# A change to a kernel

A Trainium2 kernel in raw Bass. Each change is traced through the code before it is run; then its result is given, and at the end why.

## The inputs

From the reference program:

~~~python
D_MODEL = 2048
BATCH = 1
SEQ = 128
DEPTH = 1
DEC_BATCH = 1
DEC_SEQ = 256
PAST_LEN = 128
GRID_W = 64
MIX_W = D_MODEL
ML_HEADS = 4
ML_W = MIX_W // 2
ML_DH = ML_W // ML_HEADS
SSM_W = MIX_W - ML_W
SSM_P = 64
SSM_HEADS = SSM_W // SSM_P
SSM_N = 128
SSM_G = 2
SSM_R = SSM_HEADS // SSM_G
CONV_K = 5
CONV_CH = SSM_W + 2 * SSM_G * SSM_N
D_FF = 256 * ((8 * D_MODEL // 3 + 255) // 256)
CHUNK = 128
N_MOD = 9
EPS = 1e-6
COL_SIZES = (ML_W, ML_W, ML_W, ML_W, 2 * ML_HEADS, 2 * ML_HEADS, SSM_W, CONV_CH, 2 * SSM_HEADS)
COL_SPLITS = tuple(sum(COL_SIZES[:i + 1]) for i in range(len(COL_SIZES) - 1))
IN_W = sum(COL_SIZES)
kernel_name = "hybrid_mlstm_ssd_diffusion_step"
_drawn_inputs = setup_inputs
def setup_inputs(seed: int = 0) -> dict:
    key = jax.random.key(seed)
    ks = jax.random.split(key, 26)
    nrm = lambda k, shape, s: jax.random.normal(k, shape, jnp.float32) * s
    dt0 = jnp.exp(jax.random.uniform(ks[13], (DEPTH, 2, SSM_HEADS), jnp.float32, np.log(1e-3), np.log(1e-1)))
    gate_bias = nrm(ks[12], (DEPTH, 2, 2, ML_HEADS), 0.1)
    gate_bias = gate_bias.at[:, 1].add(jnp.linspace(3.0, 6.0, ML_HEADS, dtype=jnp.float32))
    return {
        'x_prompt': nrm(ks[0], (BATCH, SEQ, D_MODEL), 1.0),
        'x_sample': nrm(ks[1], (DEC_BATCH, DEC_SEQ, D_MODEL), 1.0),
        'state_mlstm_C': nrm(ks[2], (DEC_BATCH, DEPTH, 2, ML_HEADS, ML_DH, ML_DH), 0.5),
        'state_mlstm_n': nrm(ks[3], (DEC_BATCH, DEPTH, 2, ML_HEADS, ML_DH), 0.5),
        'state_mlstm_m': nrm(ks[4], (DEC_BATCH, DEPTH, 2, ML_HEADS), 1.0),
        'state_ssm': nrm(ks[5], (DEC_BATCH, DEPTH, 2, SSM_HEADS, SSM_P, SSM_N), 0.5),
        'c': nrm(ks[6], (DEC_BATCH, D_MODEL), 1.0),
        'c_ctx': nrm(ks[7], (D_MODEL,), 1.0),
        'w_ada': nrm(ks[8], (DEPTH, D_MODEL, N_MOD * D_MODEL), D_MODEL ** -0.5),
        'b_ada': nrm(ks[9], (DEPTH, N_MOD * D_MODEL), 0.02),
        'norm_g': 1.0 + nrm(ks[10], (DEPTH, 6, D_MODEL), 0.05),
        'w_in': nrm(ks[11], (DEPTH, D_MODEL, IN_W), D_MODEL ** -0.5),
        'gate_bias': gate_bias,
        'dt_bias': dt0 + jnp.log(-jnp.expm1(-dt0)),
        'a_log': jnp.log(jax.random.uniform(ks[14], (DEPTH, 2, SSM_HEADS), jnp.float32, 1.0, 16.0)),
        'd_skip': 1.0 + nrm(ks[15], (DEPTH, SSM_HEADS), 0.1),
        'conv_w': nrm(ks[16], (DEPTH, CONV_K, CONV_CH), CONV_K ** -0.5),
        'conv_b': nrm(ks[17], (DEPTH, CONV_CH), 0.02),
        'ml_norm_g': 1.0 + nrm(ks[18], (DEPTH, ML_W), 0.05),
        'ssm_norm_g': 1.0 + nrm(ks[19], (DEPTH, SSM_W), 0.05),
        'w_out': nrm(ks[20], (DEPTH, MIX_W, D_MODEL), MIX_W ** -0.5),
        'ffn_w_gate': nrm(ks[21], (DEPTH, 2, D_MODEL, D_FF), D_MODEL ** -0.5),
        'ffn_w_up': nrm(ks[22], (DEPTH, 2, D_MODEL, D_FF), D_MODEL ** -0.5),
        'ffn_w_down': nrm(ks[23], (DEPTH, 2, D_FF, D_MODEL), D_FF ** -0.5),
    }
def setup_inputs(seed=0):
    import zlib
    import numpy as np
    out = dict(_drawn_inputs(seed))
    spreads = {}
    factors = {}
    for name, (base, spread) in spreads.items():
        noise = np.random.default_rng([zlib.crc32(name.encode()), seed]).standard_normal(out[name].shape)
        drawn = base * np.exp(spread * noise) if base else spread * noise
        out[name] = __import__('jax').numpy.asarray(drawn.astype(out[name].dtype))
    for name, factor in factors.items():
        out[name] = (out[name] * factor).astype(out[name].dtype)
    return out
~~~

## The kernel

This version passes the check below. Parts that the changes do not touch are left out, as marked.

~~~python
from contextlib import ExitStack
import concourse.bass as bass
from concourse import mybir
ALU = mybir.AluOpType
ACT = mybir.ActivationFunctionType
F32 = mybir.dt.float32
F32R = mybir.dt.float32r
P = 128
D = 2048
KT = D // P
TOK_P, TOK_S = 128, 256
TOK = TOK_P + TOK_S
NCH = TOK // P
GROUPS = ((0, TOK_P), (TOK_P, TOK))
D_FF = 256 * ((8 * D // 3 + 255) // 256)
# ... lines 16 to 34 left out
XBC_T = (SSM_W + 2 * SSM_G * SSM_N) // P
PK, PC = 4, 256
PW = PK * PC
NR, NS, AHEAD = 8, 4, 3
U = KT // PK
FFN_IT = D_FF // 512
# ... lines 41 to 49 stand in the diff
UNIT_MIX = UNIT_LOOP + 4 * (FFN_IT - 1)
UNIT_LATE = UNIT_MIX + ADA_PASS + ADA_MIX
# ... lines 52 to 58 stand in the diff
    main, ada = list(main), list(ada)
    assert body.count("m") == len(main) and body.count("a") == len(ada)
    return [(ada if kind == "a" else main).pop(0) for kind in body]
def ada_units(n, strips=None):
    return [("a" if strips is None or k < strips else "b", k, q) for k in range(n) for q in range(U)]
def ffn_pieces(n, part):
    if part == "tail":
        return [("d", 0, q) for q in range(DOWN)]
    main = [(kind, s, q) for kind, s in (("g", 0), ("d", 0), ("u", 0), ("g", 1), ("u", 1)) for q in range(DOWN if kind == "d" else U)]
    if part == "first":
        main = [(kind, 0, q) for q in range(0 if n else U - 1, U) for kind in "gu"] + main[-2 * U if n else -U - 1:]
    if n == 0:
        return spread(main, ada_units(ADA_LEAD, 0) if part == "first" else ada_units(4, 0), LEAD_BODY if part == "first" else LOOP_BODY)
    return spread(main, ada_units(2, 0), EARLY_BODY) if part == "early" else main
def sum_events(n, part):
    events, done = {}, 0
    if n == 0 and part == "loop":
# ... lines 76 to 83 stand in the diff
    return {m: events[m] for m in events if m < done}
WIDE = [(0, 4, 0), (4, 4, 8), (8, 2, 4), (10, 2, 12), (12, 2, 6), (14, 2, 14)]
# ... lines 86 to 93 stand in the diff
    START_ORDER += [("a", v, q)] + [piece for at_, piece in zip(MAIN_EXEC, GROUP_PIECES) if at_ == n]
START_AT = {piece: p for p, piece in enumerate(START_PIECES)}
N_START = len(GROUP_PIECES)
MIX_ADA = [("a", ADA_PASS + k, q) for k in range(ADA_MIX) for q in range(U)]
GATE_PIECES = spread([("x", n, q) for q in range(U) for n in (-1, 0)] + [("x", n, q) for n in range(1, XBC_T // 2) for q in range(U)], MIX_ADA, U * "m" + ADA_MIX * U * "am" + (XBC_T // 2 - ADA_MIX) * U * "m")
PASS_PIECES = [("a", 0, q) for q in range(4 * ADA_PASS)]
GATE_ORDER = PASS_PIECES + GATE_PIECES
GATE_PIECES = GATE_PIECES[:AHEAD] + PASS_PIECES + GATE_PIECES[AHEAD:]
MIX_UNITS = [("z", t, range(U)) for t in range(4)] + [("o", t, range(U)) for t in range(4)]
MIX_UNITS += [(col, h, range(U)) for h in range(HEADS) for col in "qkv"]
# ... lines 104 to 108 left out
SLOTS = [(kind, t, q, u, q == parts[0], q == parts[-1]) for u, (kind, t, parts) in enumerate(MIX_UNITS) for q in parts]
# ... lines 110 to 113 left out
SLOT_PIECES = [slot[:3] for slot in SLOTS]
_PHASES = [[k for k, _, _ in part] for part in (
    START_PIECES, ffn_pieces(0, "first"), (FFN_IT - 1) * ffn_pieces(0, "loop"), ffn_pieces(0, "tail"), GATE_PIECES, SLOT_PIECES,
    ffn_pieces(1, "first"), 4 * ffn_pieces(1, "early"), (FFN_IT - 5) * ffn_pieces(1, "loop"), ffn_pieces(1, "tail"))]
FFN1, LOOP1, TAIL1, P_GATES, P_MIX, FFN2, EARLY2, LOOP2, TAIL2, TOTAL = [
    sum(len(x) for x in _PHASES[:n + 1]) for n in range(len(_PHASES))]
P_PART = [{"first": FFN1, "loop": LOOP1}, {"first": FFN2, "early": EARLY2, "loop": LOOP2}]
GATE_STEPS = [(P_GATES + j, *piece) for j, piece in enumerate(GATE_PIECES)]
KINDS = [k for part in _PHASES for k in part]
MAIN = [p for p, k in enumerate(KINDS) if k not in "ab"]
M_OF = {p: m for m, p in enumerate(MAIN)}
# ... lines 125 to 132 left out
for n, piece in enumerate(START_ORDER):
    N_PE[START_AT[piece]] = n + 1
for n, piece in enumerate(GATE_ORDER):
    N_PE[P_GATES + GATE_PIECES.index(piece)] = N_PE[P_GATES - 1] + n + 1
N_B = counts(lambda p: KINDS[p] == "b")
N_LO = counts(lambda p: p in M_OF)
ROW_ML = (0, 64)
# ... lines 140 to 151 stand in the diff
ROOT_TILE = 10
XBC_ORDER = (4, 5, 0, 1, 2, 3)
UNIT_B, UNIT_C = 0, 1
TOK_UNITS = (0, 2, 3, 4, 5)
GATE_AT = {3: 0, 5: 1, 9: 2, 12: 3, 17: 4}
SSM_STEPS = [(g, c, d, n) for g in range(SSM_G) for n, (c, d) in enumerate(STEPS)]
PAIRS = ((0, 1), (2, 3), (5, 4))
def mix_tasks():
# ... lines 160 to 163 left out
    put(2, "cols")
# ... lines 165 to 171 left out
    for n, (g, c, d, step) in enumerate(SSM_STEPS):
# ... lines 173 to 228 left out
def at(const, i, per):
    return const if i is None else i * per + const
# ... lines 231 to 243 left out
def hybrid_step(nc, A):
    with ExitStack() as ctx:
# ... lines 246 to 250 left out
        xn_hi = sb("xn_hi", [P, KT, TOK], F32R)
        xn_lo = sb("xn_lo", [P, KT, TOK], F32R)
# ... lines 253 to 255 left out
        hid_hi = sb("hid_hi", [P, 4, TOK], F32R)
        hid_lo = sb("hid_lo", [P, 4, TOK], F32R)
# ... lines 258 to 280 left out
        PS = ctx.enter_context(nc.psum_tensor("banks", [P, 8, 512], F32))
        psum = [PS[:, b, :] for b in range(8)]
# ... lines 283 to 313 left out
        cols = am(15.125, 4 * NCH * P).rearrange("p (q c r) -> p q c r", q=4, c=NCH)
# ... lines 315 to 357 left out
        w_hi_ready, w_lo_ready, pe_piece = sem("w_hi_ready"), sem("w_lo_ready"), sem("pe_piece")
# ... lines 359 to 368 left out
        silu_ready, hid_ready = sem("silu_ready"), sem("hid_ready")
        hid_hi_ready, hid_lo_ready = sem("hid_hi_ready"), sem("hid_lo_ready")
# ... lines 371 to 393 left out
        def wait_lo(eng, p, i=None, per=0):
            eng.wait_ge(w_lo_ready, of_piece(N_LO, p, i, per))
        def wait_pe(eng, p, i=None, per=0):
            eng.wait_ge(pe_piece, of_piece(N_PE, p, i, per))
        def wait_raw(eng, p, i=None, per=0):
            eng.wait_ge(raw_loaded[p % NR], at(16 * (p // NR + 1), i, 16 * per // NR))
        def slot(p):
            return M_OF[p] % NS
# ... lines 402 to 404 left out
        def by_tile(w):
# ... lines 406 to 411 left out
        w_down = [by_tile(A["ffn_w_down"][0, n]) for n in range(2)]
# ... lines 413 to 427 left out
        def wait_lo_tiles(eng, stage, tiles):
            eng.wait_ge(xn_lo_even, KT // 2 * stage + (tiles + 1) // 2)
            if tiles > 1:
                eng.wait_ge(xn_lo_odd, KT // 2 * stage + tiles // 2)
        def ssm_before(n):
            return (sum(1 for x in SSM_STEPS[:n] if x[1]), sum(1 for x in SSM_STEPS[:n] if x[3] < N_STATE))
        def step_of(n, part, i):
            pieces = ffn_pieces(n, part)
            return 0 if i is None else len(pieces), [(P_PART[n][part] + j, *piece) for j, piece in enumerate(pieces)]
        def tail_of(n):
            return (TAIL1, TAIL2)[n]
        def ada_unit(n, part, k):
            return {"first": ADA_FIRST, "loop": UNIT_LOOP, "early": UNIT_LATE}[part] + k
        def summed(unit):
            return UNIT_SUMS <= unit < UNIT_MIX or unit >= UNIT_LATE
        def sums_before(unit):
            return unit - UNIT_SUMS - (ADA_PASS + ADA_MIX if unit >= UNIT_LATE else 0)
# ... lines 445 to 447 left out
        def gate_bank(n, part, s):
            return 4 if n == 0 and part == "first" and s else 0
        ADA_SEQ = [v for v, _, _ in WIDE] + [UNIT_MIX] + [UNIT_MIX + ADA_PASS + k for k in range(ADA_MIX)]
        def ada_bank(unit):
            return psum[6 + ADA_SEQ.index(unit) % 2]
# ... lines 453 to 459 stand in the diff
        def token_bank(cc, c):
            return (5, 0, 1)[c] if cc % 2 else 2 + c
        OUT_BLOCKS = [(c, cc) for c in range(NCH) for cc in range(4)]
        OUT_BANKS = (7, 6, 4, 3, 2)
        def unit_end(u):
            return P_MIX + max(j for j, slot in enumerate(SLOTS) if slot[3] == u)
        def unit_banks(u):
            return 0 if u % 2 else 2
        def wait_evicted(eng, u):
# ... lines 469 to 477 left out
            else:
                eng.wait_ge(y_done, Y2_BASE + 2 * OUT_DONE.index(t) + 2)
        FRESH_FIRST = [P_GATES, FFN2]
        assert all(p in M_OF for p in FRESH_FIRST)
        with nc.Block() as block:
            @block.sync
            def _(sp):
                def load(p, src, i=None, per=0, tiles=PK):
                    old = p - NR
                    if old >= 0 and KINDS[old] == "a":
                        wait_pe(sp, old, i, per)
                    elif old >= 0 and KINDS[old] == "b":
                        sp.wait_ge(ada_mac, of_piece(N_B, old, i, per, OPS_PIECE))
                    elif old >= 0:
                        wait_lo(sp, old, i, per)
                    dst = w_raw[:, p % NR, :].rearrange("p (k n) -> p k n", k=tiles)
                    sp.dma_start(dst, src).then_inc(raw_loaded[p % NR], 16)
                def block_of(w, c0, q):
                    return w[:, PK * q:PK * q + PK, bass.ds(c0, PC)]
                def load_rows(p, unit, q, h):
                    n = PK // h
                    load(p, w_ada[:, n * q:n * q + n, PC * unit:PC * (unit + h)], tiles=n)
                def load_wide(p, j, k0, i=None, per=0):
                    src = w_down[1][:, bass.ds(k0 + 2 * (j % 2), 2), 512 * (j // 2):512 * (j // 2) + 512]
                    load(p, src, i, per, 2)
                def ffn_step(n, part, it0, i):
                    per, pieces = step_of(n, part, i)
                    f0 = 0 if i is None else i * 512 + 512 * it0
                    u0 = ada_unit(n, part, 0) if i is None else i * ADA_STEPS[part] + ada_unit(n, part, 0)
                    for p, kind, s, q in pieces:
                        if kind in "ab":
                            src = block_of(w_ada, (u0 + s) * PC, q)
                        elif kind == "d" and n:
                            load_wide(p, q, i * PK + PK * (it0 - 1), i, per)
                            continue
                        elif kind == "d":
                            src = w_down[n][:, bass.ds(i * PK + PK * (it0 - 1), PK), PC * q:PC * q + PC]
                        else:
                            src = block_of(w_gate[n] if kind == "g" else w_up[n], f0 + PC * s, q)
                        load(p, src, i, per)
                def ffn(n):
                    for part, it0, times in FFN_PARTS[n]:
                        if times == 1:
                            ffn_step(n, part, it0, None)
# ... lines 522 to 532 stand in the diff
                        sp.dma_start(x_tok[:, 1:3, :], A["x_sample"][0].rearrange("(c p) n -> p c n", p=P)).then_inc(x_loaded, 16)
                    if kind == "a":
                        load_rows(p, WIDE_OF[v][1], q, WIDE_OF[v][0])
                    else:
                        load(p, block_of(w_gate[0] if kind == "g" else w_up[0], PC * v, q))
                ffn(0)
                sp.wait_ge(gw_ready, 1)
                for p, kind, n, q in GATE_STEPS:
                    if kind == "a":
                        load_rows(p, UNIT_MIX + n, q, ada_wide(UNIT_MIX + n))
                    elif n < 0:
                        load(p, gw_pad[:, PK * q:PK * q + PK, :])
                    else:
                        load(p, block_of(w_in, COL_XBC + PC * XBC_ORDER[n], q))
                column = {"z": COL_Z, "o": COL_O, "q": COL_Q, "k": COL_K, "v": COL_V}
                for j, (kind, t, q, u, first, last) in enumerate(SLOTS):
                    load(P_MIX + j, block_of(w_in, column[kind] + PC * t, q) if kind in column else block_of(w_out, PC * t, q))
# ... lines 550 to 554 left out
                for n, (c, cc) in enumerate(OUT_BLOCKS):
# ... lines 556 to 562 left out
            @block.tensor
            def _(pe):
                def product(out, w, off, hi, lo, start, stop):
                    wh = w_hi[:, w, off:off + P]
                    pe.matmul(out, wh, hi, start=start, stop=False)
                    pe.matmul(out, wh, lo, start=False, stop=False)
# ... lines 569 to 580 stand in the diff
                    n = PK // h
                    wait_raw(pe, p)
                    if q == 0:
                        if unit in (WIDE[0][0], WIDE[1][0]):
                            pe.wait_ge(ada_clear, 1)
                        else:
                            pe.wait_ge(ada_done, ada_free(unit))
                    for s in range(PK):
                        last = pe.matmul(ada_bank(unit)[32 * s:32 * s + 2, 0:PC], cT[:, n * q + s // h, :],
                                         w_raw[:, p % NR, s * PC:s * PC + PC], start=(q == 0), stop=(q == KT // n - 1))
                    last.then_inc(pe_piece, 1)
                def ada_sum_rows(unit, i=None, each=0):
                    if unit == UNIT_LATE:
                        pe.wait_ge(ada_clear, 2)
                    pe.wait_ge(ada_mac, at(OPS_UNIT * (sums_before(unit) + 1), i, OPS_UNIT * each))
                    pe.wait_ge(ada_done, at(unit, i, each))
# ... lines 597 to 601 left out
                def ada_columns(unit, i=None, each=0):
                    h = ada_wide(unit)
                    pe.wait_ge(ada_row_ready, at(unit + h, i, each))
                    if summed(unit):
                        pe.matmul(psum[7][:, PC:PC + 4], ada_row[:, 0:P], idn[:, 0:P:32], start=True, stop=True).then_inc(ada_cols, 1)
                        return
                    for f in range(2):
                        last = pe.matmul(ada_bank(unit)[:, PC + 2 * h * f:PC + 2 * h * f + 2 * h], ada_row[:, P * f:P * f + P], SEL[h],
                                         start=True, stop=True)
                    last.then_inc(ada_cols, h)
# ... lines 612 to 614 left out
                def square_sum(name, k):
                    base, count = SQ[name]
                    pe.wait_ge(sq_ready, base + k + 1)
                    if k == 0 and base:
                        pe.wait_ge(std_ready, SQ_ORDER.index(name))
                    pe.matmul(sum_bank(name)[:, 0:TOK], ones[:, :], sq[:, (base + k) % 2, :], start=(k == 0),
                              stop=(k == KT - 1)).then_inc(ss_mm, 1)
                def added_sum(name):
# ... lines 623 to 625 left out
                    if base:
                        pe.wait_ge(std_ready, SQ_ORDER.index(name))
# ... lines 628 to 642 left out
                for n, (v, q) in enumerate(ADA_PIECES):
                    ada_piece(START_AT["a", v, q], q, v)
                    if pending is not None:
                        ada_columns(pending)
# ... lines 647 to 649 left out
                    if n == U - 1:
# ... lines 651 to 653 left out
                    if n == len(ADA_PIECES) - 1:
                        ada_columns(pending)
                    for at_, (kind, s, part) in zip(MAIN_EXEC, GROUP_PIECES):
                        if at_ == n:
                            pe.wait_ge(xT_ready, KT)
                            pe.wait_ge(x_rows, 1)
                            unit_piece(START_AT[kind, s, part], part, 4 * s if kind == "g" else 2, fresh=0)
# ... lines 661 to 670 left out
                    if t == ROOT_TILE:
                        pe.wait_ge(x_diag, 1)
                        pe.matmul(ROOT_BANK[:, 0:TOK], ones[:, :], x_dia[:, :, :].rearrange("p c t -> p (c t)"), start=True, stop=True).then_inc(x_spread, 1)
                def ffn(n):
                    tiles_before = KT * (FFN_IT * n) + (KT if n else 0)
# ... lines 676 to 683 stand in the diff
                            pe.wait_ge(y_done, at(Y3_BASE + Y3_STEP * it + NCH * (cc - 1), i, Y3_STEP))
                        for c in range(NCH):
                            out = psum[token_bank(cc, c)][:, :]
                            for k in range(2):
                                kk = 2 * half + k
                                hi, lo = hid_hi[:, kk, P * c:P * c + P], hid_lo[:, kk, P * c:P * c + P]
                                wh, wl = w_hi[:, slot(p), 512 * k:512 * k + 512], w_lo[:, slot(p), 512 * k:512 * k + 512]
                                pe.matmul(out, hi, wh, start=(kk == 0), stop=False)
                                pe.matmul(out, lo, wh, start=False, stop=False)
                                last = pe.matmul(out, hi, wl, start=False, stop=(kk == PK - 1))
                        last.then_inc(pe_piece, 1)
                    def down_piece(p, j, it, i=None, part=None):
                        if n:
                            wide_piece(p, j, it, i, part)
                            return
                        wait_lo(pe, p, i, 0 if i is None else len(ffn_pieces(n, part)))
                        if j == 0:
                            pe.wait_ge(hid_lo_ready, at(4 * (FFN_IT * n + it + 1), i, 4))
                        if j >= 2:
                            pe.wait_ge(y_done, at(tiles_before + KT * it + 2 * j - 2, i, KT))
                        for f in range(2):
                            bank = (4 if j % 2 else 2) + f
                            for k in range(PK):
# ... lines 707 to 712 stand in the diff
                        events, done = sum_events(n, part), 0
                        for p, kind, s, q in pieces:
                            if kind == "b":
                                continue
                            read = 4 * (FFN_IT * n + it0) + 2 * s
                            if kind == "g" and q == 0 and read:
                                pe.wait_ge(silu_ready, at(read, i, 4))
                            if kind == "u" and q == 0 and (s or first) and read:
                                pe.wait_ge(hid_ready, at(read, i, 4))
                            if n and q == 0 and not first and (kind, s) in (("u", 0), ("g", 1)):
                                pe.wait_ge(y_done, at(Y3_BASE + Y3_STEP * (it0 - 1) + (Y3_STEP if s else 3 * NCH), i, Y3_STEP))
                            elif kind == "u" and q == 0 and not first and n == 0:
                                pe.wait_ge(y_done, at(tiles_before + KT * (it0 - 1) + (KT if s else KT - 2), i, KT))
                            if kind == "d":
                                down_piece(p, q, it0 - 1, i, part)
                            else:
                                fresh = (2 if n else 0) if first and (kind, s) == ("g", 0) else None
                                unit_piece(p, q, gate_bank(n, part, s) if kind == "g" else 2, i, per, fresh)
                            for what, b in events.get(done, ()):
                                (ada_sum_rows if what == "sums" else ada_columns)(ada_unit(n, part, b), i, ADA_STEPS[part])
                            done += 1
                    for part, it0, times in FFN_PARTS[n]:
                        if times == 1:
                            step(part, it0, None)
# ... lines 737 to 746 stand in the diff
                    for p, kind, n, q in GATE_STEPS:
                        if kind == "a" and n == 0 and q0 <= q < q1:
                            ada_piece(p, q, UNIT_MIX)
                ffn(0)
                pass_pieces(0, NR)
                for k in range(KT):
                    square_sum("x1", k)
                pass_pieces(NR, 4 * ADA_PASS)
                stay_awake(WAKE_PASS)
                def conv_transposes(n):
                    for f in range(2):
                        m = 2 * TOK_UNITS.index(n) + f
# ... lines 759 to 766 left out
                for p, kind, n, q in GATE_STEPS:
                    if kind == "a":
                        if n == 0:
                            continue
                        if n == ADA_PASS and q == 0:
                            ada_columns(UNIT_MIX)
                        ada_piece(p, q, UNIT_MIX + n)
                        if q == U - 1:
                            pending = UNIT_MIX + n
# ... lines 776 to 780 left out
                    unit_piece(p, q, 0 if n % 2 else 2, fresh=1 if n < 0 else None)
                    if pending is not None:
                        ada_columns(pending)
                        pending = None
                    if q == U - 1 and n - 1 in TOK_UNITS:
                        conv_transposes(n - 1)
                def mix_piece(j):
                    kind, t, q, u, first, last = SLOTS[j]
# ... lines 789 to 794 left out
                    if kind in "AFB":
                        pe.wait_ge(mix_lo, 4 * OUT_PARTS.index(q) + 4)
# ... lines 797 to 800 left out
                    ins.then_inc(pe_piece, 1)
# ... lines 802 to 820 left out
                def state(d):
                    pe.wait_ge(sr_loaded, 32)
                    pe.wait_ge(dec_ready, 1)
                    for half in range(2):
                        if d:
                            pe.wait_ge(st_ready, half + 1)
# ... lines 827 to 975 left out
                for n, (c, cc) in enumerate(OUT_BLOCKS):
                    if n >= len(OUT_BANKS):
                        pe.wait_ge(out_ready, n - len(OUT_BANKS) + 1)
                    elif OUT_BANKS[n] < 6:
                        pe.wait_ge(y_done, Y3_BASE + Y3_STEP * FFN_IT - NCH)
# ... lines 981 to 985 left out
            def _(act):
                def split(p, i=None, per=0):
                    first, p = p, ahead(p)
                    if p is not None and first not in FRESH_FIRST:
                        make_hi(p, i, per)
                def make_hi(p, i=None, per=0):
                    wait_raw(act, p, i, per)
                    if M_OF[p] >= NS:
                        wait_pe(act, MAIN[M_OF[p] - NS], i, per)
                    act.activation(w_hi[:, slot(p), :], w_raw[:, p % NR, :], ACT.Copy).then_inc(w_hi_ready, 1)
# ... lines 996 to 1003 left out
                def hi_of(stage, tiles=range(KT)):
                    for k in tiles:
                        act.wait_ge(xt_done, KT * stage + k + 1)
                        for grp, (t0, t1) in enumerate(GROUPS):
                            last = act.activation(xn_hi[:, k, t0:t1] if k % 2 else xt[:, k % 4, t0:t1], xt[:, k % 4, t0:t1], ACT.Identity,
                                                  bias=modT[:, 3 * stage * KT + k, grp:grp + 1])
                        if k % 2 == 0:
                            last.then_inc(hn_ready, 1)
                            act.wait_ge(hn_ready, KT // 2 * stage + k // 2 + 1)
                            last = act.activation(xn_hi[:, k, :], xt[:, k % 4, :], ACT.Copy)
                        last.then_inc(xn_hi_ready, 1)
                def ffn(n):
                    def posts(part, it, s, kind, p_end, i, per):
                        for f in range(2):
                            m = 4 * (FFN_IT * n + it) + 2 * s + f
                            if kind == "g":
                                if f == 0:
                                    wait_pe(act, p_end, i, per)
                                if m >= 2:
                                    act.wait_ge(hid_ready, at(m - 1, i, 4))
                                act.activation(sg[:, f, :], psum[gate_bank(n, part, s) + f][:, 0:TOK], ACT.Silu).then_inc(silu_ready, 1)
                            else:
                                act.wait_ge(hid_ready, at(m + 1, i, 4))
                                act.activation(hid_hi[:, 2 * s + f, :], hidf[:, f, :], ACT.Copy).then_inc(hid_hi_ready, 1)
                    def step(part, it0, i):
                        per, pieces = step_of(n, part, i)
                        for p, kind, s, q in pieces:
                            early = part == "first" and n == 0 and s == 0
                            if kind not in "ab" and not early:
                                split(p, i, per)
# ... lines 1034 to 1040 stand in the diff
                            step(part, it0, None)
                        else:
                            with act.Fori(0, times) as i:
                                step(part, it0, i)
                        if part == "early":
                            act.wait_ge(g_ready, 1)
                            for g in range(2):
                                act.dma_start(g_wait[g].rearrange("(k p) -> p k", p=P), coefG[:, :, g], allow_slow_non_contiguous=True).then_inc(g_stored, 16)
                    name, added = "y1", KT * (FFN_IT - 1)
# ... lines 1050 to 1052 left out
                    for j in range(DOWN):
                        split(tail_of(n) + j)
# ... lines 1055 to 1061 left out
                for n, src in enumerate((A["c_ctx"], A["c"][0])):
                    act.dma_start(vec_rows[KT * n:KT * n + KT, 4, :], src.rearrange("(k p) -> k p", p=P)).then_inc(cond_loaded, 16)
                for n, (rows, block_, src) in enumerate((
# ... lines 1065 to 1124 left out
                for p, kind, n, q in GATE_STEPS:
# ... lines 1126 to 1128 left out
                    if n >= 0 and q == U - 1:
                        for f in range(2):
# ... lines 1131 to 1133 left out
                            else:
                                dst = cvs[:, f, :]
                                if n > 2:
                                    act.wait_ge(conv_tr, 2 * TOK_UNITS.index(n) + f - 1)
# ... lines 1138 to 1199 left out
                def carried_numerators(h, pair):
                    if pair:
                        act.wait_ge(m_int, 2 * h + pair)
                        act.wait_ge(m_h, 3 * h + pair)
                        for s, n in enumerate(PAIRS[pair]):
                            c, d = STEPS[n]
                            row = ROW_ML[d] + h
                            act.activation(ti[:, s, :], psum[6 + s][:, 0:VW], ACT.Copy, scale=cols[:, C_E, c, row:row + 1]).then_inc(m_ti, 1)
# ... lines 1208 to 1226 left out
                def mix_high(part):
# ... lines 1228 to 1234 left out
                    for k in range(4 * part, 4 * part + 4):
                        act.activation(xn_hi[:, k, :], mix_tile(k), ACT.Copy).then_inc(mix_hi, 1)
# ... lines 1237 to 1296 left out
            def _(dve):
# ... lines 1298 to 1314 left out
                def inverse_root(name):
                    dve.wait_ge(std_ready, SQ_ORDER.index(name) + 1)
# ... lines 1317 to 1366 left out
                def ada_rows_out(p, unit):
                    wait_pe(dve, p)
                    if unit:
                        dve.wait_ge(ada_cols, unit)
                    dve.tensor_copy(ada_row[:, :], ada_bank(unit)[:, 0:PC]).then_inc(ada_row_ready, ada_wide(unit))
                def ada_mac_piece(p, q, i, per):
# ... lines 1373 to 1375 left out
                    for k in range(PK):
                        for g in range(2):
                            o = 2 * k + g
                            before = of_piece(N_B, p, None, per, OPS_PIECE) - OPS_PIECE + o - 1
                            if before > 0:
                                dve.wait_ge(ada_mac, of_piece(N_B, p, i, per, OPS_PIECE) - OPS_PIECE + o - 1 if i is not None else before)
# ... lines 1382 to 1389 left out
                def ada_sums_out(unit, i=None, each=0):
                    dve.wait_ge(ada_summed, at(sums_before(unit) + 1, i, each))
                    dve.tensor_copy(ada_row[:, 0:P], psum[7][:, 0:P]).then_inc(ada_row_ready, 1)
                def ada_store(unit, i=None, each=0, t0=None):
                    h = ada_wide(unit)
                    dve.wait_ge(ada_cols, at(unit + h, i, each))
# ... lines 1396 to 1426 left out
                def ffn(n):
                    tiles_before = KT * (FFN_IT * n) + (KT if n else 0)
                    def add_wide(p, j, it, i=None, per=0):
# ... lines 1430 to 1433 left out
                        for c in range(NCH):
                            if it or i is not None:
                                dve.wait_ge(y_done, at(Y3_BASE + Y3_STEP * (it - 1) + NCH * cc + c + 1, i, Y3_STEP))
                            tile = y_tok[:, c, 512 * cc:512 * cc + 512]
                            dve.tensor_tensor(tile, tile, psum[token_bank(cc, c)][:, :], ALU.add).then_inc(y_done, 1)
                    def add_down(p, j, it, i=None, per=0):
                        if n:
                            add_wide(p, j, it, i, per)
                            return
                        wait_pe(dve, p, i, per)
                        for f in range(2):
                            t = 2 * j + f
                            if it or i is not None:
                                before = tiles_before + KT * it + t + 1 - KT
                                if before > 0:
                                    dve.wait_ge(y_done, at(before, i, KT))
                            dve.tensor_tensor(y[:, t, :], y[:, t, :], psum[(4 if j % 2 else 2) + f][:, 0:TOK], ALU.add).then_inc(y_done, 1)
                    def hidden(p_end, it, s, i, per):
                        wait_pe(dve, p_end, i, per)
                        for f in range(2):
                            m = 4 * (FFN_IT * n + it) + 2 * s + f
                            dve.wait_ge(silu_ready, at(m + 1, i, 4))
                            if m >= 2:
                                dve.wait_ge(hid_lo_ready, at(m - 1, i, 4))
                            dve.tensor_tensor(hidf[:, f, :], sg[:, f, :], psum[2 + f][:, 0:TOK], ALU.mult).then_inc(hid_ready, 1)
                    def step(part, it0, i):
                        per, pieces = step_of(n, part, i)
                        events, done = sum_events(n, part), 0
                        for p, kind, s, q in pieces:
# ... lines 1463 to 1465 left out
                            if kind == "d":
                                add_down(p, q, it0 - 1, i, per)
                            if kind == "u" and q == U - 1:
                                hidden(p, it0, s, i, per)
                            for what, b in events.get(done, ()):
                                (ada_sums_out if what == "sums" else ada_store)(ada_unit(n, part, b), i, ADA_STEPS[part])
                            done += 1
                    for part, it0, times in FFN_PARTS[n]:
                        if times == 1:
                            step(part, it0, None)
                            dve.wait_ge(y_zeroed, n + 1)
                        else:
                            with dve.Fori(0, times) as i:
                                step(part, it0, i)
# ... lines 1480 to 1487 stand in the diff
                            continue
                        if j == 0:
                            ada_store(UNIT_MIX - 1)
                        if j == 0:
                            dve.wait_ge(hid_lo_ready, 4 * FFN_IT * (n + 1))
# ... lines 1493 to 1540 left out
                dve.wait_ge(ada_done, UNIT_MIX)
# ... lines 1542 to 1547 left out
                def gate_part(m):
                    if m == 0:
                        wait_pe(dve, next(p for p, *piece in GATE_STEPS if piece == ["x", -1, U - 1]))
# ... lines 1551 to 1664 left out
                def columns():
                    for kind in range(4):
# ... lines 1667 to 1669 left out
                        dve.tensor_copy(cols[:, kind, :, :], psum[4 + kind][:, 0:TOK].rearrange("p (c r) -> p c r", c=NCH)).then_inc(cols_ready, 1)
                    dve.tensor_copy(dbc[:, :], psum[7][:, TOK:TOK + P]).then_inc(dec_ready, 1)
                def state(d):
                    for half in range(2):
                        dve.wait_ge(st_tr, 2 * d + half + 1)
                        dve.tensor_copy(ST[:, d, GRP_W * half:GRP_W * half + GRP_W], psum[6 + half][:, :]).then_inc(st_ready, 1)
# ... lines 1676 to 1685 left out
                def weights(n):
                    g, c, d, step = SSM_STEPS[n]
                    half = seg[:, n % 2, 0:4, :]
                    dve.wait_ge(cb_ready, 2)
                    dve.wait_ge(ss_exp, n + 1)
                    dve.tensor_tensor(half, half, cb_all[:, NCH * g + c, :].unsqueeze(1).broadcast_to((P, 4, P)), ALU.mult).then_inc(ss_wd, 1)
# ... lines 1692 to 1778 left out
                def numerators(h, pair):
                    first, second = [P * c + ROW_ML[d] + h for c, d in (STEPS[n] for n in PAIRS[pair])]
# ... lines 1781 to 1806 left out
                def state_update(h, n):
                    c, d = STEPS[n]
                    row = ROW_ML[d] + h
                    b0 = 6 if n in (1, 2) else 4
                    dve.wait_ge(m_upd, N_STATE * h + n + 1)
                    if c:
                        dve.wait_ge(c_loaded[h % 2], 64 * (h // 2 + 1))
                        dve.scalar_tensor_tensor(out=cst[h % 2][:, d, :, :], in0=cst[h % 2][:, d, :, :], scalar=dbc[:, row:row + 1],
                                                 in1=PS[:, b0:b0 + 2, 0:VW], op0=ALU.mult, op1=ALU.add).then_inc(m_c, 1)
                    else:
                        if h:
                            dve.wait_ge(m_cstored, 64 * h)
                        dve.tensor_copy(c_out[n][:, :, :], PS[:, b0:b0 + 2, 0:VW]).then_inc(m_c, 1)
# ... lines 1820 to 1911 left out
                dve.wait_ge(y_done, KT * (FFN_IT + 1))
# ... lines 1913 to 1924 left out
            def _(pool):
                own = Tally(pool, pool_step)
                link = own.link
                def split(p, i=None, per=0):
                    first, p = p, ahead(p)
                    if p is not None and first not in FRESH_FIRST:
                        make_lo(p, i, per)
                def make_lo(p, i=None, per=0):
                    pool.wait_ge(w_hi_ready, of_piece(N_HI, p, i, per))
                    pool.tensor_tensor(w_lo[:, slot(p), :], w_raw[:, p % NR, :], w_hi[:, slot(p), :].bitcast(F32),
                                       ALU.subtract).then_inc(w_lo_ready, 1)
                def even_low(stage, tiles=range(0, KT, 2)):
                    for k in tiles:
                        pool.wait_ge(xn_hi_ready, KT * stage + k + 1)
                        pool.tensor_tensor(xn_lo[:, k, :], xt[:, k % 4, :], xn_hi[:, k, :].bitcast(F32), ALU.subtract).then_inc(xn_lo_even, 1)
# ... lines 1940 to 1943 left out
                def ffn(n):
                    def hid_lo_part(it, s, i):
                        for f in range(2):
                            m = 4 * (FFN_IT * n + it) + 2 * s + f
                            pool.wait_ge(hid_hi_ready, at(m + 1, i, 4))
                            pool.tensor_tensor(hid_lo[:, 2 * s + f, :], hidf[:, f, :], hid_hi[:, 2 * s + f, :].bitcast(F32),
                                               ALU.subtract).then_inc(hid_lo_ready, 1)
                    def step(part, it0, i):
                        per, pieces = step_of(n, part, i)
                        for p, kind, s, q in pieces:
                            early = part == "first" and n == 0 and s == 0
                            if kind not in "ab" and not early:
                                split(p, i, per)
                            if n and part == "first" and (kind, s) == ("g", 1):
                                last = pool.memset(y[:, 4 * q:4 * q + 4, :], 0.0)
                                if q == U - 1:
                                    last.then_inc(y_zeroed, 1)
# ... lines 1961 to 1967 stand in the diff
                            step(part, it0, None)
                        else:
                            with pool.Fori(0, times) as i:
                                step(part, it0, i)
                    for j in range(DOWN):
                        split(tail_of(n) + j)
# ... lines 1974 to 2001 left out
                for kind, k in PREPARE:
                    if kind == "t":
                        even_low(0, (2 * k,))
                    else:
                        make_lo(MAIN[k])
# ... lines 2007 to 2043 left out
                def weights(n):
                    g, c, d, step = SSM_STEPS[n]
                    half = seg[:, n % 2, 4:8, :]
                    pool.wait_ge(cb_ready, 2)
                    pool.wait_ge(ss_exp, n + 1)
                    pool.tensor_tensor(half, half, cb_all[:, NCH * g + c, :].unsqueeze(1).broadcast_to((P, 4, P)), ALU.mult).then_inc(ss_wp, 1)
# ... lines 2050 to 2112 left out
~~~

## The check

Each version is built for the chip and then run in the instruction-level simulator with its race detector on. The run must end, and the outputs must be finite and agree with the reference within bounds. A version can fail by a data race, a semaphore race, a deadlock, NaN or inf, wrong values, a read of memory that it has not written, or a refusal by the build. The simulator fills memory that was never written with NaN and refuses most reads of bytes that still belong to an earlier tile. The race detector takes semaphore waits and drains, with what follows from them, as order. Queue order serves between TensorE's matmuls and transposes, except in the row-tile case below; on another engine it does not order a compute instruction's write after an earlier compute instruction's read, whatever the distance. It also counts as data races, when nothing orders them, two engines on one PSUM bank and 32-partition quadrant, reads included; two matmuls from different row tiles of one tiling mode into one bank and quadrant; and two Pool instructions in which different Q7 cores both read or both write the same 16 partitions, the cores being counted from each operand's start partition. A wait on an engine's compute instruction covers its earlier compute instructions. Most reads of SBUF or PSUM bytes last written under another tensor's name are refused, padding included.

## Change 1, to the kernel above

~~~diff
--- before.py
+++ after.py
@@ -41,9 +41,9 @@
 DOWN = D // PC
 ADA_T = N_MOD * KT
 ADA_FIRST = KT
-ADA_LEAD = 2
+ADA_LEAD = 1
 ADA_STEPS = {"first": 0, "loop": 4, "early": 2}
-ADA_PASS, ADA_MIX = 4, 2
+ADA_PASS, ADA_MIX = 4, 3
 FFN_PARTS = [[("first", 0, 1), ("loop", 1, FFN_IT - 1)], [("first", 0, 1), ("early", 1, 4), ("loop", 5, FFN_IT - 5)]]
 UNIT_LOOP = ADA_FIRST + ADA_LEAD
 UNIT_SUMS = ADA_FIRST
@@ -52,7 +52,7 @@
 OPS_PIECE = 2 * PK
 OPS_UNIT = OPS_PIECE * U
 SPREAD_END = "amamamm"
-LEAD_BODY = "mmaaaaam" + SPREAD_END
+LEAD_BODY = "mmam" + SPREAD_END
 LOOP_BODY = "mmmam" + 5 * SPREAD_END
 EARLY_BODY = "mmm" + 4 * "ammam" + 9 * "m"
 def spread(main, ada, body):
@@ -76,8 +76,7 @@
         events[0] = [("cols", -1)]
     for kind, s, q in ffn_pieces(n, part):
         if kind == "b" and q == U - 1:
-            lag = 2 if part == "first" and s == 0 else 1
-            for m, what in ((done + lag, "sums"), (done + lag + 1, "cols")):
+            for m, what in ((done + 1, "sums"), (done + 2, "cols")):
                 events.setdefault(m, []).append((what, s))
         done += kind not in "ab"
     assert all(what == "cols" and m == done for m in events if m >= done for what, _ in events[m])
@@ -86,8 +85,8 @@
 WIDE_OF = {v: (h, c) for v, h, c in WIDE}
 ADA_PIECES = [(v, q) for v, h, _ in WIDE for q in range(4 * h)]
 GROUP_PIECES = [(kind, s, q) for q in range(U - 1) for kind, s in (("g", 0), ("u", 0), ("g", 1))]
-MAIN_LOAD = (32, 36, 40, 44, 48, 52, 55, 57, 59)
-MAIN_EXEC = (37, 41, 45, 49, 53, 57, 60, 63, 63)
+MAIN_LOAD = (28, 33, 37, 42, 46, 50, 54, 57, 59)
+MAIN_EXEC = (36, 39, 43, 47, 51, 55, 59, 63, 63)
 START_PIECES, START_ORDER = [], []
 for n, (v, q) in enumerate(ADA_PIECES):
     START_PIECES += [("a", v, q)] + [piece for at_, piece in zip(MAIN_LOAD, GROUP_PIECES) if at_ == n]
@@ -140,12 +139,13 @@
 ROW_SS = (32, 96)
 SCAN = ((0, 64), (64, 128))
 MASKED = -1e30
-WAKE_Y, WAKE_X, WAKE_PASS = 20, 34, 8
+WAKE_Y, WAKE_X, WAKE_PASS = 20, 34, 24
 STEPS = ((0, 0), (0, 1), (1, 0), (2, 1), (2, 0), (1, 1))
 N_STATE = 4
 FIRST_VISIT = (0, 2, 3)
-PREPARE = [("t", 0), ("w", 0), ("t", 1), ("w", 1), ("t", 2), ("t", 3), ("w", 2), ("w", 3), ("w", 4), ("t", 4), ("t", 5), ("w", 5), ("w", 6), ("w", 7), ("w", 8),
-           ("t", 6), ("w", 9), ("t", 7), ("w", 10)]
+TAIL_ORDER = ((0, 1, 2, 3, 4, 5, 6, 7), (2, 0, 1, 3, 4, 5, 6, 7))
+PREPARE = [("w", 0), ("t", 0), ("t", 1), ("w", 1), ("t", 2), ("t", 3), ("w", 2), ("w", 3), ("w", 4), ("t", 4), ("t", 5), ("w", 5), ("w", 6), ("w", 7), ("w", 8),
+           ("w", 9), ("w", 10), ("t", 6), ("t", 7), ("w", 11), ("w", 12)]
 CLEAR_AT = (2, 3, 6, 7)
 FIRST_TILE = 2
 X_LOAD = 0
@@ -453,7 +453,7 @@
         def ada_wide(unit):
             return ADA_PASS if unit == UNIT_MIX else WIDE_OF[unit][0] if unit in WIDE_OF else 1
         def ada_free(unit):
-            return unit if unit >= UNIT_MIX else ADA_SEQ[ADA_SEQ.index(unit) - 1]
+            return unit if unit == UNIT_MIX else ADA_SEQ[ADA_SEQ.index(unit) - 1]
         Y2_BASE = KT * FFN_IT
         Y3_BASE = KT * (FFN_IT + 1)
         Y3_STEP = 4 * NCH
@@ -522,11 +522,11 @@
                         else:
                             with sp.Fori(0, times) as i:
                                 ffn_step(n, part, it0, i)
-                    for j in range(DOWN):
+                    for m, j in enumerate(TAIL_ORDER[n]):
                         if n:
-                            load_wide(tail_of(n) + j, j, D_FF // P - PK)
+                            load_wide(tail_of(n) + m, j, D_FF // P - PK)
                         else:
-                            load(tail_of(n) + j, w_down[n][:, D_FF // P - PK:, PC * j:PC * j + PC])
+                            load(tail_of(n) + m, w_down[n][:, D_FF // P - PK:, PC * j:PC * j + PC])
                 for p, (kind, v, q) in enumerate(START_PIECES):
                     if p == X_LOAD:
                         sp.dma_start(x_tok[:, 0, :], A["x_prompt"][0]).then_inc(x_loaded, 16)
@@ -569,12 +569,13 @@
                     return pe.matmul(out, w_lo[:, w, off:off + P], hi, start=False, stop=stop)
                 def unit_piece(p, q, b0, i=None, per=0, fresh=None):
                     wait_lo(pe, p, i, per)
-                    if fresh is not None:
-                        wait_lo_tiles(pe, fresh, PK * (q + 1))
-                    for f in range(2):
-                        for k in range(PK):
-                            last = product(psum[b0 + f][:, 0:TOK], slot(p), k * PC + f * P, xn_hi[:, PK * q + k, :],
-                                           xn_lo[:, PK * q + k, :], q == 0 and k == 0, q == U - 1 and k == PK - 1)
+                    by_column = [(f, k) for f in range(2) for k in range(PK)]
+                    by_tile = [(f, k) for k in range(PK) for f in range(2)]
+                    for f, k in by_column if fresh is None else by_tile:
+                        if fresh is not None and f == 0:
+                            wait_lo_tiles(pe, fresh, PK * q + k + 1)
+                        last = product(psum[b0 + f][:, 0:TOK], slot(p), k * PC + f * P, xn_hi[:, PK * q + k, :],
+                                       xn_lo[:, PK * q + k, :], q == 0 and k == 0, q == U - 1 and k == PK - 1)
                     last.then_inc(pe_piece, 1)
                 def ada_piece(p, q, unit):
                     h = ada_wide(unit)
@@ -676,8 +677,10 @@
                     def wide_piece(p, j, it, i=None, part=None):
                         cc, half = divmod(j, 2)
                         wait_lo(pe, p, i, 0 if i is None else len(ffn_pieces(n, part)))
-                        if j == 0:
-                            pe.wait_ge(hid_lo_ready, at(4 * (FFN_IT * n + it + 1), i, 4))
+                        if j == 0 or part is None:
+                            pe.wait_ge(hid_lo_ready, at(4 * (FFN_IT * n + it + 1) - (0 if half or part is not None else 2), i, 4))
+                        if part is None and j in (0, 2):
+                            pe.wait_ge(*((silu_ready if j else hid_ready), 4 * FFN_IT * (n + 1)))
                         if j == 2 and part is not None:
                             pe.wait_ge(silu_ready, at(4 * (FFN_IT * n + it + 1) + 2, i, 4))
                         if half == 0 and cc >= 2:
@@ -707,6 +710,22 @@
                                 last = product(psum[bank][:, 0:TOK], slot(p), k * PC + f * P, hid_hi[:, k, :],
                                                hid_lo[:, k, :], k == 0, k == PK - 1)
                         last.then_inc(pe_piece, 1)
+                    def first_two_down(p):
+                        hid_before = 4 * (FFN_IT * n + FFN_IT - 1)
+                        wait_lo(pe, p + 1)
+                        for j, half in ((1, 0), (0, 0), (0, 1), (1, 1)):
+                            if j == half:
+                                pe.wait_ge(hid_ready, hid_before + 4)
+                            if j != half:
+                                pe.wait_ge(hid_lo_ready, hid_before + 2 * half + 2)
+                            for f in range(2):
+                                for k in (2 * half, 2 * half + 1):
+                                    last = product(psum[(4 if j else 2) + f][:, 0:TOK], slot(p + j), k * PC + f * P, hid_hi[:, k, :],
+                                                   hid_lo[:, k, :], k == 0, k == PK - 1)
+                            if half:
+                                last.then_inc(pe_piece, 1)
+                            elif j == 0:
+                                ada_columns(UNIT_MIX - 1)
                     def step(part, it0, i):
                         per, pieces = step_of(n, part, i)
                         first = i is None
@@ -737,10 +756,11 @@
                         else:
                             with pe.Fori(0, times) as i:
                                 step(part, it0, i)
-                    for j in range(DOWN):
-                        down_piece(tail_of(n) + j, j, FFN_IT - 1)
-                        if n == 0 and j == 0:
-                            ada_columns(UNIT_MIX - 1)
+                    if n == 0:
+                        first_two_down(tail_of(n))
+                    for m, j in enumerate(TAIL_ORDER[n]):
+                        if n or j >= 2:
+                            down_piece(tail_of(n) + m, j, FFN_IT - 1)
                     if n == 0:
                         added_sum("y1")
                 def pass_pieces(q0, q1):
@@ -1034,7 +1054,7 @@
                             if kind in "gu" and q == U - 1:
                                 posts(part, it0, s, kind, p, i, per)
                             if kind == "u" and early:
-                                for m in MAIN[N_START + 2:N_START + 2 + AHEAD]:
+                                for m in MAIN[N_START + 4:N_START + 2 + AHEAD]:
                                     make_hi(m)
                     for part, it0, times in FFN_PARTS[n]:
                         if times == 1:
@@ -1480,8 +1500,8 @@
                         if part == "early":
                             late_coefs()
                     name = "y1"
-                    for j in range(DOWN):
-                        add_down(tail_of(n) + j, j, FFN_IT - 1)
+                    for m, j in enumerate(TAIL_ORDER[n]):
+                        add_down(tail_of(n) + m, j, FFN_IT - 1)
                         if n:
                             if j % 2:
                                 finished(j // 2)
@@ -1961,7 +1981,7 @@
                             if kind == "u" and q == U - 1:
                                 hid_lo_part(it0, s, i)
                             if kind == "u" and early:
-                                for m in MAIN[N_START + 2:N_START + 2 + AHEAD]:
+                                for m in MAIN[N_START + 4:N_START + 2 + AHEAD]:
                                     make_lo(m)
                     for part, it0, times in FFN_PARTS[n]:
                         if times == 1:
~~~

### Trace

1. Hunks in order.
- ADA_LEAD 2→1, ADA_MIX 2→3: unit numbering, `ada_mac`, `ada_done`, banks 6/7.
- LEAD_BODY: order of the FFN-1 "first" pieces, ring `w_raw`.
- `sum_events`: the lag becomes 1.
- MAIN_LOAD, MAIN_EXEC: start-phase load and execution positions.
- WAKE_PASS, TAIL_ORDER, PREPARE: warm-up count, tail order, preparation order.
- `ada_free`: the `ada_done` threshold.
- SP tail: position `m` apart from block `j`.
- `unit_piece`: fresh pieces go tile by tile, with finer `xn_lo` waits.
- `wide_piece`: new tail waits on `hid_lo_ready`, `hid_ready`, `silu_ready`.
- `first_two_down`: banks 2 to 5.
- PE tail loop; ACT early list; DVE tail; Pool early list.

2. Unit counts. D_FF = 5632, FFN_IT = 11. UNIT_LOOP = 17, UNIT_MIX = 17+40 = 57, UNIT_LATE = 57+4+3 = 64 as before; four early trips of 2 end at 72 = 144/2. `sums_before(64)` = 64−16−7 = 41 = 57−16. The counts agree.

3. Spread bodies. LEAD_BODY is "mmamamamamm": 7 m, 4 a. The main list is g3, u3 plus the last five, 7; `ada_units(1, 0)` gives 4 b. The gate body has 4+12+12 = 28 m for 8+20 main pieces, and 12 a for 3 units. The asserts hold.

4. Does the first-to-loop boundary still match? SP reads `KINDS[old]` for p−8 even on later trips, so the last 8 of "first" must look like the last 8 of the loop. Both are "mamamamm". The loop has 40 pieces and 24 mains, multiples of 8 and 4. It closes.

5. Sum events. In "first" the fourth b stands after 5 mains, so sums fall at 6 and cols at 7 = `done`. The assert admits that, the filter drops it, and the loop's `events[0] = [("cols", -1)]` serves unit UNIT_LOOP−1 = 16. On the last trip unit 56's cols are left to the tail, where `ada_columns(UNIT_MIX - 1)` stands, matching DVE's `ada_store(UNIT_MIX - 1)`.

6. Is the relaxed `ada_free` enough? ADA_SEQ is 0,4,8,10,12,14,57,61,62,63 on banks 6,7,6,7,6,7,6,7,6,7. Unit 61 (bank 7) waits for 57: every summed unit through 56 has left bank 7. Unit 62 (bank 6) waits for 61: the four of UNIT_MIX are stored. Unit 63 (bank 7) waits for 62: unit 61 is stored. Each wait names the bank's previous user. Unit 61's columns follow the next main, before unit 62 finishes, so no cycle shows.

7. Unit 63 now runs after `conv_transposes(0)`, beside mains 12 to 15 of the gate phase. Could they share bank 7? The transposes' bank is in left-out lines; that stays open. Nothing printed shows a clash.

8. Start ring. Main positions are 29,35,40,46,51,56,61,65,68. A load at pos+8 needs `w_lo` of that main; main j ≥ 4 needs PE to have done main j−4. Main 4 (51) needs exec after ada 36 at position 38, below 59. Main 8 (68) needs ada 51 at position 57, below 76. All fit.

9. PREPARE against modulation. Tiles 0–7 need unit 4's columns, issued after ada 32 (position 33). w0 now precedes t0 and frees the load at 37. w1 waits for t0, t1, wanted at load 43. w3 comes before t4, so load 54 does not wait for tiles 8–11, whose columns follow ada 48 at position 53. Main 5 executes after ada 55; w5 follows t4, t5, ready after 48. w9 and w10 need mains 5 and 6 (exec 55, 59). t6, t7 need the final columns, issued at n = 63 before mains 7 and 8. w11, w12 need mains 7, 8, which need only tiles 8–11. No cycle on Pool.

10. Could DVE's order matter? Main 3 moved from exec 49 to 47, ahead of the columns of unit 10 (after ada 48). It needs tiles 4–7, odd ones included. If DVE stored unit 10 before those tiles, PE and DVE would block each other. DVE's order is left out; tiles 4–7 need no unit after unit 4. Likewise main 0 at 36 needs `xT_ready` 16, whose transposes are left out. These remain open.

11. Early lists. PREPARE now holds w11 and w12; `MAIN[N_START + 4:N_START + 2 + AHEAD]` is MAIN[13:14], then main 11's split gives 14. No main is skipped or doubled. Raw piece 76 (main 11) replaces position 68, main 8, whose w8 comes earlier.

12. `unit_piece`. For q = 0, k = 0 the wait asks for 1 tile: one even low. For k = 1 it is even 1, odd 1; at k = 3 even 2, odd 2, as the old wait asked. Every tile read is covered. Two banks interleave, each with `start` only at its own q = 0, k = 0; the Trainium skill says `first_mm` clears only its own bank, so the neighbour's sum is kept. The local `by_tile` shadows the outer function only inside `unit_piece`.

13. `first_two_down`, hid_before = 40. (1,0): `hid_lo_ready` 42 covers k 0, 1; banks 4, 5 were emptied, since u1 waited for `y_done` of the whole previous down. (0,0): `hid_ready` 44 means DVE has read banks 2, 3. (0,1): `hid_lo_ready` 44 covers k 2, 3. (1,1) follows it. `start` is at k = 0 only, `stop` at 3. The increments come in order, tail+0 then tail+1, and `wait_lo(pe, p + 1)` covers both weights. `ada_columns(56)` between needs DVE's `ada_sums_out`, issued in the last loop trip, before DVE's tail waits: no cycle.

14. Second tail, order 2,0,1,3. j = 2 writes banks 5, 0, 1: `silu_ready` 88 means ACT has read banks 0, 1; bank 5 was freed by g1's `y_done` wait. j = 0 writes 2, 3, 4 after `hid_ready` 88; bank 4 is free by the same wait. Half 0 asks `hid_lo_ready` 86 (k 0, 1), half 1 asks 88. j = 4 reuses 2, 3, 4 after NCH `y_done` counts.

15. Is that `y_done` count still column block 0? The odd pieces occur as 1, 3, 5, 7, so `finished` runs 0, 1, 2, 3. The early lines of `add_wide` are left out, but its tile is chosen by cc; if it adds at the half that ends a block, block 0 comes first. SP, PE and DVE use the same `tail_of(n) + m`, so raw slots match.

16. WAKE_PASS 24 only raises the `stay_awake` argument; its body is left out. Modulation unit 57 moves from loop to mix pass: it belongs to the stage-2 group 56–63, first used in FFN 2.

17. Weighing. No printed line fails. The riskiest access is the tail product into banks 0, 1, 5 ahead of block 0; it is closed by `pe.wait_ge(*((silu_ready if j else hid_ready), ...))` and g1's `y_done` wait. What remains is a possible deadlock at the moved start positions or a bank 7 clash with the conv transposes, both resting on unseen lines. The forecast is a pass.

Verdict before the run: it passes the check (chance of passing: 80 in 100).

### Result

The version passed the check.

## Why change 1 passed

A near version failed with a data race:

~~~text
PsumBankConflict: PSUM bank conflict (core 0): DVE READ(banks) and the earlier PE WRITE(banks) both use PSUM bank 2, partitions 0-31, and nothing orders them: the earlier instruction is PE instruction #6671 and engine DVE is only synchronized with PE instructions through #6666.
Prior Instruction I-3058 :  PE Matmult wait:S[hid_lo_ready]>=42 out=[dt.float32@banks_set+1024:[[4096, 128], [1, 384]]] in=[dt.float32r@hid_hi_set:[[1536, 128], [1, 384]], dt.float32r@w_hi_set:[[4096, 128], [1, 128]]] start_tensor_calc=True stop_tensor_calc=False tile_size=(128, 128) tile_position=(0, 0) 
[cut]
~~~

From that version to this one (the hunks that bear on the fault; 2 others are left out):

~~~diff
--- before.py
+++ after.py
@@ -711,18 +713,18 @@
                     def first_two_down(p):
                         hid_before = 4 * (FFN_IT * n + FFN_IT - 1)
-                        for half in range(2):
-                            for j in range(2):
-                                if half == 0:
-                                    wait_lo(pe, p + j)
-                                if j == 0:
-                                    pe.wait_ge(hid_lo_ready, hid_before + 2 * half + 2)
-                                for f in range(2):
-                                    for k in (2 * half, 2 * half + 1):
-                                        last = product(psum[(4 if j else 2) + f][:, 0:TOK], slot(p + j), k * PC + f * P, hid_hi[:, k, :],
-                                                       hid_lo[:, k, :], k == 0, k == PK - 1)
-                                if half:
-                                    last.then_inc(pe_piece, 1)
-                                elif j == 0:
-                                    ada_columns(UNIT_MIX - 1)
+                        wait_lo(pe, p + 1)
+                        for j, half in ((1, 0), (0, 0), (0, 1), (1, 1)):
+                            if j == half:
+                                pe.wait_ge(hid_ready, hid_before + 4)
+                            if j != half:
+                                pe.wait_ge(hid_lo_ready, hid_before + 2 * half + 2)
+                            for f in range(2):
+                                for k in (2 * half, 2 * half + 1):
+                                    last = product(psum[(4 if j else 2) + f][:, 0:TOK], slot(p + j), k * PC + f * P, hid_hi[:, k, :],
+                                                   hid_lo[:, k, :], k == 0, k == PK - 1)
+                            if half:
+                                last.then_inc(pe_piece, 1)
+                            elif j == 0:
+                                ada_columns(UNIT_MIX - 1)
                     def step(part, it0, i):
                         per, pieces = step_of(n, part, i)
~~~

The riskiest place is the first product into bank 2 in `first_two_down`. That bank still holds the up projection of s = 1, which DVE's `hidden` reads: `dve.tensor_tensor(hidf[:, f, :], sg[:, f, :], psum[2 + f][:, 0:TOK], ALU.mult).then_inc(hid_ready, 1)`. With n = 0 and FFN_IT = 11, `hid_before` is 40, and those two reads raise `hid_ready` to 43 and 44.

The near version began with j = 0 after only `hid_lo_ready` 42. That count covers m = 40 and 41 (s = 0) and says nothing of m = 42 and 43. Its message fits: a PE matmul waiting `hid_lo_ready>=42` writes offset 1024, which is bank 2, and conflicts with a DVE read. The DVE instruction is cut off, so the multiply for m = 42 is likely.

This version starts with block 1 in banks 4 and 5, emptied before u1 by the `y_done` wait, and then runs `if j == half: pe.wait_ge(hid_ready, hid_before + 4)` before block 0 touches banks 2 and 3.

The rule is the check's, repeated in the message: two engines on one bank and quadrant need an order. The Trainium skill's PSUM page also says such collisions raise an error on the chip and corrupt data; the near version on a chip is not run.

The trace in hindsight. The forecast was right. Step 13 decided it: "hid_ready 44 means DVE has read banks 2, 3" is the ordering that the near version lacked. Step 17 ranked the FFN 2 tail as riskiest, while the near failure came in the FFN 1 tail, already closed in step 13. Steps 7, 10, 15 and 16 rested on left-out lines; the pass settles in the simulator the doubts about bank 7 and the conv transposes, DVE's start order and the order of the block additions.

To carry over. When a matmul is moved earlier into a PSUM bank, check that its wait, or an earlier wait of PE (here the `y_done` wait before u1 for banks 4 and 5), covers the last read of that bank by the other engine; a semaphore that shows only its operands are ready, here `hid_lo_ready` for the first half, does not.
